# A change to a kernel

A Trainium2 kernel in Tile. Each change is traced through the code before it is run; then its result is given, and at the end why.

## The inputs

From the reference program:

~~~python
D_MODEL = 1024
BATCH = 1
SEQ = 256
DEPTH = 2
GRID_W = 64
Q_BLOCK = 128
N_BRANCHES = 4
BRANCH_WIDTH = 256
A_Q_HEADS = 4
A_KV_HEADS = 2
A_HEAD_DIM = 64
ROPE_THETA = 10000.0
SSM_HEADS = 4
SSM_HEAD_DIM = 64
SSM_GROUPS = 2
SSM_STATE = 128
SSM_CONV = 5
SSM_CHUNK = 128
DIFF_HEADS = 4
DIFF_QK_DIM = 32
DIFF_V_DIM = 64
REL_BUCKETS = 32
REL_MAX_DIST = 128
SGU_GROUPS = 4
SGU_GROUP_DIM = 64
SGU_CHUNK = 128
N_EXPERTS = 16
EC_CAPACITY = 2
D_FF_EXPERT = 1024
PLE_DIM = 256
EPS = 1e-6
IN_SIZES = (
    A_Q_HEADS * A_HEAD_DIM, A_KV_HEADS * A_HEAD_DIM, A_KV_HEADS * A_HEAD_DIM,
    SSM_HEADS * SSM_HEAD_DIM, SSM_HEADS * SSM_HEAD_DIM,
    SSM_GROUPS * SSM_STATE, SSM_GROUPS * SSM_STATE, SSM_HEADS, SSM_HEADS,
    DIFF_HEADS * 2 * DIFF_QK_DIM, DIFF_HEADS * 2 * DIFF_QK_DIM, DIFF_HEADS * DIFF_V_DIM,
    2 * SGU_GROUPS * SGU_GROUP_DIM,
)
IN_WIDTH = sum(IN_SIZES)
CONV_CH = SSM_HEADS * SSM_HEAD_DIM + 2 * SSM_GROUPS * SSM_STATE
~~~

The reference program's inputs, by name, type and shape:

~~~text
x: float32 [1, 256, 1024]
p: float32 [2, 1, 256, 256]
rel_bias: float32 [32, 4]
g_mix: float32 [2, 1024]
w_in: float32 [2, 1024, 2824]
g_qnorm: float32 [2, 64]
g_knorm: float32 [2, 64]
conv_w: float32 [2, 5, 768]
conv_b: float32 [2, 768]
dt_bias_f: float32 [2, 4]
dt_bias_b: float32 [2, 4]
a_log_f: float32 [2, 4]
a_log_b: float32 [2, 4]
d_skip: float32 [2, 4]
g_ssm: float32 [2, 256]
lambda_q1: float32 [2, 32]
lambda_k1: float32 [2, 32]
lambda_q2: float32 [2, 32]
lambda_k2: float32 [2, 32]
g_diff: float32 [2, 64]
g_sgu: float32 [2, 256]
w_spatial: float32 [2, 4, 128, 128]
b_spatial: float32 [2, 4, 128]
w_branch: float32 [2, 4, 256, 1024]
w_branch_gate: float32 [2, 1024, 4096]
w_out: float32 [2, 1024, 1024]
g_moe: float32 [2, 1024]
w_router: float32 [2, 1024, 16]
w_exp_gate: float32 [2, 16, 1024, 1024]
w_exp_up: float32 [2, 16, 1024, 1024]
w_exp_down: float32 [2, 16, 1024, 1024]
g_ple: float32 [2, 1024]
w_ple_gate: float32 [2, 1024, 1024]
w_ple: float32 [2, 256, 1024]
g_final: float32 [1024]
~~~

## The kernel

This version passes the check below. Parts that the changes do not touch are left out, as marked.

~~~python
import collections
import math
from contextlib import ExitStack
import concourse.bass as bass
import concourse.tile as tile
from concourse import mybir
from concourse._compat import with_exitstack
F32 = mybir.dt.float32
F32R = mybir.dt.float32r
AF = mybir.ActivationFunctionType
OP = mybir.AluOpType
AX = mybir.AxisListType
PSUM = bass.MemoryType.PSUM
DRAM = bass.MemoryType.DRAM
L = 2
S = 256
D = 1024
EPS = 1e-6
# ... lines 19 to 22 left out
SPLIT_PRIO = 300
# ... lines 24 to 29 left out
    o, at = {}, 0
# ... lines 31 to 36 left out
SM1, SM1W = offsets([("gmix", 8), ("cw", 30), ("cb", 6), ("gssm", 2), ("gdiff", 1), ("gsgu", 2), ("bsp", 256),
# ... lines 38 to 41 left out
def encoder_kernel(ctx: ExitStack, tc: tile.TileContext, x, w_in, w_bg, w_br, w_out, w_eg, w_eu, w_ed,
                   w_pg, w_ple, sm1, sm2, gfin, cst, ctr, oh, rb, out):
    nc = tc.nc
    cp = ctx.enter_context(tc.tile_pool(name="cp", bufs=1))
# ... lines 46 to 71 left out
    V, A, G, T = (Engine(e, n) for e, n in ((nc.vector, "V"), (nc.scalar, "A"), (nc.gpsimd, "G"), (nc.tensor, "T")))
    def act(o, i, f=AF.Identity, **kw):
        A.activation(o, i, f, **kw)
    def stt(o, a, s, b, op0, op1, **kw):
        V.scalar_tensor_tensor(o, a, s, b, op0=op0, op1=op1, **kw)
    def tts(o, a, s1, s2, op0, op1=None):
        if op1 is None:
            V.tensor_scalar(o, a, s1, None, op0=op0)
        else:
            V.tensor_scalar(o, a, s1, s2, op0=op0, op1=op1)
    def mm_bank():
        return pp.tile([128, 512], F32, tag="mm", name="mm", bufs=4)
    def au_bank():
        return pp.tile([128, 512], F32, tag="au", name="au", bufs=4)
    def m(shape, tag, bufs=1, dt=F32):
        return mp.tile(shape, dt, tag=tag, name=tag, bufs=bufs)
    arena = cp.tile([128, NSLOT * SLOT + 1024], F32, name="arena")
    def cut(base, o, shape):
# ... lines 90 to 92 left out
        elif len(shape) == 3:
            v = v.rearrange("p (a b c) -> p a b c", a=shape[0], b=shape[1])
        return v
    def ar(slot, off, shape):
        return cut(arena, slot * SLOT + off, shape)
# ... lines 98 to 115 left out
    fslot = [ar(i, 0, (SLOT,)) for i in range(NSLOT)]
    WONLY = fslot[12:]
    ring = collections.deque(WONLY)
    RX = {}
    def split_memory(dt):
# ... lines 121 to 123 left out
        RX["xh"], RX["xl"] = t[:, :SLOT], t[:, SLOT:2 * SLOT]
        RX["hi"], RX["lo"] = Rot(t, 2 * SLOT, 3, (1024,)), Rot(t, 2 * SLOT + 3072, 3, (1024,))
    def branch_memory(dt):
# ... lines 127 to 129 left out
        RX["oh"], RX["ol"] = Rot(t, 0, 3, (2, S)), Rot(t, 1536, 1, (2, S))
        RX["ol"].v += r_rows.v
# ... lines 132 to 144 left out
    def done(slot):
        ring.append(slot)
    C = cp.tile([128, CSTW], F32, name="C")
    X = cp.tile([128, 8, S], F32, name="X")
    s1 = cp.tile([128, SM1W], F32, tag="s1", name="s1")
    xv = x.rearrange("(k p) s -> p k s", p=128)
    OHs = ar(7, 1536, (512,))[:32]
# ... lines 152 to 156 left out
    for k in range(0, 8, 4):
        nc.sync.dma_start(w0[:, k:k + 4], w_in[0][:, X0:X0 + 256].rearrange("(k p) n -> p k n", p=128)[:, k:k + 4])
        nc.sync.dma_start(X[:, k:k + 4], xv[:, k:k + 4])
# ... lines 160 to 170 left out
    def load_g2(l):
        v = sm2[l]
        for i in range(2):
            for c in range(2):
                nc.gpsimd.dma_start(g2[64 * i:64 * i + 64, c], bass.AP(
                    tensor=v.tensor, offset=v.offset + SM2["gmoe"][0] + i + c * SM2W, ap=[[2 * SM2W, 64], [2, 4]]))
# ... lines 177 to 186 left out
    ident = cc("id")
    nhalf = cp.tile([128, 16], F32, name="nhalf")
    V.memset(nhalf, -0.5)
    onec = cp.tile([128, 1], F32, name="onec")
    V.memset(onec, 1.0)
    gf = cp.tile([128, 8], F32, name="gf")
    CT = ar(7, 512, (CTRW,))
# ... lines 194 to 199 left out
    rbc = cp.tile([128, S], F32, name="rbc")
    BT = cp.tile([128, 4, 384], F32, name="BT")
    def rel_bias_rows():
        r = []
        for h in range(4):
            ps = au_bank()
            T.matmul(ps, RB[:, h:h + 1].to_broadcast([32, 128]), OHs, start=True, stop=True)
            r.append(r_e().rearrange("p a b -> p (a b)"))
            act(r[h], ps)
        return r
    def rel_bias_tiles():
        scr = dp.tile([4, 128, 512], F32, name="scr")
        for h in range(4):
            G.dma_start(scr[h], bias_rows[h])
            yield
        sa = scr[:]
        G.dma_start(BT, bass.AP(tensor=sa.tensor, offset=sa.offset + 127, ap=[[511, 128], [65536, 4], [1, 384]]))
    def rpow(o, i):
        n = i.shape[-1]
        G.tensor_tensor(o, i, nhalf[:i.shape[0], :n], op=OP.pow)
    class Stat:
        def __init__(self, mem):
            self.sq = cut(mem, 0, (4, 2, S))
            self.ps = None
        def square(self, j):
            act(self.sq[:, j], X[:, 2 * j:2 * j + 2], AF.Square, scale=1.0 / 32)
        def fold(self, j):
            G.tensor_tensor(self.sq[:, 0], self.sq[:, 0], self.sq[:, j], op=OP.add)
        def sum(self, j, last):
            if self.ps is None:
                self.ps = au_bank()
                self.started = False
            for i in range(2):
                for t in range(2):
# ... lines 234 to 242 stand in the diff
    def spread_rstd(rstd, dst):
        ps = au_bank()
        for t in range(2):
            T.matmul(ps[:, t * 128:(t + 1) * 128], rstd[:, t:t + 1].to_broadcast([128, 128]), ident,
                     start=True, stop=True)
        act(dst, ps[:, :S])
    def split(src, shape, prio=SPLIT_PRIO):
        hi = RX["hi"]().rearrange("p (a b) -> p a b", a=shape[0])
        lo = RX["lo"]().rearrange("p (a b) -> p a b", a=shape[0])
        with tc.high_priority(offset=prio):
            act(hi, src)
            V.tensor_tensor(lo, src, hi.bitcast(F32), op=OP.subtract)
        return hi, lo
    def split_x(k, src, g):
        xh, xl = cut(RX["xh"], 0, (8, S)), cut(RX["xl"], 0, (8, S))
        act(xh[:, k], src, scale=g[:, k:k + 1])
        stt(xl[:, k], src, g[:, k:k + 1], xh[:, k].bitcast(F32), OP.mult, OP.subtract)
        return xh, xl
    class Blocks(list):
        def __getitem__(self, i):
            return list.__getitem__(self, i[1] if isinstance(i, tuple) else i)
    def tmm(ps, w, x, K, start=True, stop=True):
        for k in range(K):
            T.matmul(ps, w[0][k], x[0][:, k], start=(start and k == 0), stop=False)
            T.matmul(ps, w[0][k], x[1][:, k], start=False, stop=False)
            T.matmul(ps, w[1][k], x[0][:, k], start=False, stop=(stop and k == K - 1))
    def tchunk(part, ct, ps, xT, start=True, stop=True):
        hi, lo = split(part[:, :, ct * 128:(ct + 1) * 128], (8, 128))
        tmm(ps, [[v[:, k] for k in range(8)] for v in (hi, lo)], xT, 8, start, stop)
    def tslot(wsrc, xT):
        part, slot = load((8, 256), kview(wsrc))
        ps = mm_bank().rearrange("p (i s) -> p i s", i=2)
        for i in range(2):
            tchunk(part, i, ps[:, i], xT)
        done(slot)
        return ps
    def npart(part, k0, K, pss, xT, N):
        xh, xl = xT
        kn = part.shape[1]
        step = 1024 // N
        for a in range(0, kn, step):
            hi, lo = split(part[:, a:a + step], (step, N))
            for kk in range(step):
                k = k0 + a + kk
                for t in range(2):
                    ts = slice(t * 128, (t + 1) * 128)
                    T.matmul(pss[t], xh[:, k, ts], hi[:, kk], start=(k == 0), stop=False)
                    T.matmul(pss[t], xh[:, k, ts], lo[:, kk], start=False, stop=False)
                    T.matmul(pss[t], xl[:, k, ts], hi[:, kk], start=False, stop=(k == K - 1))
# ... lines 292 to 295 left out
    def nchunk512(wsrc, xT):
        pss = [mm_bank(), mm_bank()]
        v = kview(wsrc)
        for a in range(2):
            part, slot = load((4, 512), v[:, 4 * a:4 * a + 4, :])
            npart(part, 4 * a, 8, pss, xT, 512)
            done(slot)
        return pss
    def nchunk256(wsrc, xT):
        pss = [mm_bank()[:, :256], mm_bank()[:, :256]]
        part, slot = load((8, 256), kview(wsrc))
        npart(part, 0, 8, pss, xT, 256)
        done(slot)
        return pss
    def gelu2(v, n):
        w = r_gw()
        act(w, v, AF.Square)
        tts(w, w, 0.044715, 1.0, OP.mult, OP.add)
        V.tensor_tensor(w, w, v, op=OP.mult)
        act(w, w, AF.Tanh, scale=GELU_C)
        stt(v, w, 1.0, v, OP.add, OP.mult)
    def hilo_out(src, scale):
        oh_, ol_ = RX["oh"](), RX["ol"]()
        for ct in range(2):
            sc = scale if not isinstance(scale, bass.AP) else scale[:, ct:ct + 1]
            act(oh_[:, ct], src[:, ct], scale=sc)
            stt(ol_[:, ct], src[:, ct], sc, oh_[:, ct].bitcast(F32), OP.mult, OP.subtract)
        return oh_, ol_
    class Start:
        def __init__(self, l, s1):
            self.g = s1[:, SM1["gmix"][0]:SM1["gmix"][0] + 8]
            self.st = Stat(fslot[11])
            self.p0 = mm_bank()
            if l:
                (self.x, self.xs), self.z = (self.part(l, c) for c in (X0, Z0))
                self.w = [split(self.x[:, :, c * 128:(c + 1) * 128], (8, 128), 0) for c in range(2)]
# ... lines 332 to 334 left out
            self.w = [[RX[n]().rearrange("p (a b) -> p a b", a=8) for n in ("hi", "lo")] for c in range(2)]
        def split_w(self, ks):
            for c, (hi, lo) in enumerate(self.w):
                src = self.x[:, ks, c * 128:(c + 1) * 128]
                act(hi[:, ks], src)
                V.tensor_tensor(lo[:, ks], src, hi[:, ks].bitcast(F32), op=OP.subtract)
# ... lines 341 to 344 left out
        def next_step(self):
            self.zw = split(self.z[0][:, 0:4], (4, 256), 0)
        def split(self, j):
            for k in (2 * j, 2 * j + 1):
                self.xT = split_x(k, X[:, k], self.g)
        def multiply(self, j):
            for k in (2 * j, 2 * j + 1):
                for c in range(2):
                    o, (hi, lo) = self.p0[:, c * 256:(c + 1) * 256], self.w[c]
                    T.matmul(o, hi[:, k], self.xT[0][:, k], start=(k == 0 and c == 0), stop=False)
                    T.matmul(o, hi[:, k], self.xT[1][:, k], start=False, stop=False)
                    T.matmul(o, lo[:, k], self.xT[0][:, k], start=False, stop=(k == 7 and c == 1))
    def mixer(l, s1, s2, first):
# ... lines 358 to 362 left out
        xT = first.xT
# ... lines 364 to 371 left out
        def high(src, shape):
            hi = RX["hi"]().rearrange("p (a b) -> p a b", a=shape[0])
            act(hi, src)
            return hi, RX["lo"]().rearrange("p (a b) -> p a b", a=shape[0]), src
        def low(w):
            V.tensor_tensor(w[1], w[2], w[0].bitcast(F32), op=OP.subtract)
        def t_steps(wsrc, x, result, apart=False):
# ... lines 379 to 387 left out
            def products(i, w):
                if i == 0 or apart:
                    box["ps"] = mm_bank().rearrange("p (i s) -> p i s", i=2)
                tmm(box["ps"][:, 0 if apart else i], [[v[:, k] for k in range(8)] for v in w[:2]], x, 8)
# ... lines 392 to 396 left out
        def n_steps(wsrc, N, result, part=None):
# ... lines 398 to 411 left out
            def products(c, w):
                if c == 0:
                    box["ps"] = [mm_bank()[:, :N], mm_bank()[:, :N]]
                for kk in range(step):
                    k = c * step + kk
                    for t in range(2):
                        ts = slice(t * 128, (t + 1) * 128)
                        o = box["ps"][t]
                        T.matmul(o, xT[0][:, k, ts], w[0][:, kk], start=(k == 0), stop=False)
                        T.matmul(o, xT[0][:, k, ts], w[1][:, kk], start=False, stop=False)
                        T.matmul(o, xT[1][:, k, ts], w[0][:, kk], start=False, stop=(k == 7))
# ... lines 423 to 426 left out
        def conv(c0):
            def result(i, ps):
# ... lines 429 to 431 left out
                V.tensor_tensor(buf[:, 2:258], ps, rbc, op=OP.mult)
                yield
                act(acc, buf[:, 0:256], scale=w[:, ci * 5:ci * 5 + 1], bias=sv("cb")[:, ci:ci + 1])
                act(tmp, buf[:, 1:257], scale=w[:, ci * 5 + 1:ci * 5 + 2])
                G.tensor_tensor(acc, acc, tmp, op=OP.add)
                yield
                for j in range(2, 5):
                    stt(acc, buf[:, j:j + 256], w[:, ci * 5 + j:ci * 5 + j + 1], acc, OP.mult, OP.add)
                yield
                th, o = r_cth(), r_xbc()
                act(th, acc, AF.Tanh, scale=0.5)
                yield
                stt(o, th, 1.0, acc, OP.add, OP.mult)
                xbc[ci] = o
            return result
        z2 = ar(1, 512, (2, S))
        def z_result(ps):
            yield
            for t in range(2):
                act(z2[:, t], ps[t], scale=rstd[:, t:t + 1])
            yield
            th = r_gw().rearrange("p (t c) -> p t c", t=2)
            act(th, z2, AF.Tanh, scale=0.5)
            yield
            stt(z2.rearrange("p t c -> p (t c)"), th.rearrange("p t c -> p (t c)"), 1.0,
                z2.rearrange("p t c -> p (t c)"), OP.add, OP.mult)
        cq, ck, cv = ar(3, 0, (2, S)), ar(3, 512, (2, S)), ar(3, 1024, (2, S))
        def qk(o, scale):
            def result(ps):
                if scale is None:
                    V.tensor_tensor(o, ps, rbc[:, None, :].to_broadcast([128, 2, S]), op=OP.mult)
                else:
                    stt(o, ps, scale, rbc[:, None, :].to_broadcast([128, 2, S]), OP.mult, OP.mult)
                yield
            return result
        def natural(o):
            def result(ps):
                yield
                for t in range(2):
                    act(o[:, t], ps[t], scale=rstd[:, t:t + 1])
# ... lines 472 to 475 left out
        def decays():
            dw = sv("dtw").rearrange("p (k n) -> p k n", k=8)
            V.tensor_tensor(dw, dw,
                            sv("gmix")[:, :, None].to_broadcast([128, 8, 32]), op=OP.mult)
# ... lines 480 to 527 left out
        def scan():
# ... lines 529 to 555 left out
            def decay_rows(i):
# ... lines 557 to 559 left out
                pr = Ps[i] = au_bank()
# ... lines 561 to 571 left out
            def decay(i):
# ... lines 573 to 575 left out
                E_, pr = r_E(), Ps[i]
# ... lines 577 to 581 left out
            def weights(i):
# ... lines 583 to 585 left out
                W_, E_ = r_W(), Es[i]
# ... lines 587 to 590 left out
            def values(h):
                hs = slice(h * 64, (h + 1) * 64)
# ... lines 593 to 725 left out
        def grouped():
# ... lines 727 to 758 left out
            def turned(t):
                ps = mm_bank()
                for i in range(3):
                    T.transpose(ps[:, i * 128:(i + 1) * 128], qr[:, i * 128:(i + 1) * 128], ident)
                yield
                ts = slice(t * 128, (t + 1) * 128)
                act(qT[:, :, ts], ps[:, :256].rearrange("p (r s) -> p r s", r=2))
                act(kT[:, ts], ps[:, 256:384])
                yield
# ... lines 768 to 791 left out
            def exponentials(r):
                for h in (r, r + 2):
# ... lines 794 to 798 left out
                    for qt in range(2):
                        act(e[:, qt], pl[:, qt * 256:(qt + 1) * 256], AF.Exp, scale=0.125, bias=mx[:, qt:qt + 1],
                            accum_out=sm[:, qt:qt + 1])
                    st["e", h] = e, sm
            def scale(r):
                for h in (r, r + 2):
                    e, sm = st["e", h]
                    V.reciprocal(sm, sm)
                    for qt in range(2):
                        tts(e[:, qt], e[:, qt], sm[:, qt:qt + 1], None, OP.mult)
            def turn(r):
                for h in (r, r + 2):
                    ps = st["ps", h] = mm_bank()
                    for kt in range(2):
                        for qt in range(2):
                            T.transpose(ps[:, kt * 256 + qt * 128:kt * 256 + (qt + 1) * 128],
                                        st["e", h][0][:, qt, kt * 128:(kt + 1) * 128], ident)
# ... lines 816 to 826 left out
            stages = (logits, exponentials, scale, turn, spread_out)
# ... lines 828 to 838 left out
        uT, vn = ar(6, 1152, (2, S)), ar(7, 0, (2, S))
        def gelu2(v):
# ... lines 841 to 843 left out
            tts(w, w, 0.044715, 1.0, OP.mult, OP.add)
            V.tensor_tensor(w, w, v, op=OP.mult)
            yield
            act(w, w, AF.Tanh, scale=GELU_C)
            yield
            stt(v, w, 1.0, v, OP.add, OP.mult)
            yield
        def spatial():
# ... lines 852 to 857 left out
            tts(ssd, ssd, 1.0 / 256, 4.0 * EPS, OP.mult, OP.add)
            rpow(ssd, ssd)
            yield
            for t in range(2):
                tts(vn[:, t], vn[:, t], ssd[:, t:t + 1], None, OP.mult)
            yield
            ps = au_bank()
# ... lines 865 to 871 left out
            pd = ar(7, 1536, (2, S))
            for ct in range(2):
                stt(pd[:, ct].rearrange("p (c t) -> p c t", c=2), ps[:, ct * 256:(ct + 1) * 256].rearrange(
                    "p (c t) -> p c t", c=2), sv("gsgu")[:, ct:ct + 1],
                    sv("bsp")[:, None, ct * 128:(ct + 1) * 128].to_broadcast([128, 2, 128]), OP.mult, OP.add)
# ... lines 877 to 883 left out
        mg = ar(11, 0, (8, S))
        TH = {}
        def gates(n, result):
            r = []
            for i in range(4):
                r += t_steps(w_bg[l][:, n * D + i * 256:n * D + (i + 1) * 256], xT, lambda ps, i=i: result(n, i, ps))
            return r
        def gate(n, i, ps):
# ... lines 892 to 894 left out
            V.tensor_tensor(sl, ps, rbc[:, None, :].to_broadcast([128, 2, S]), op=OP.mult)
            yield
            act(sl, sl, AF.Tanh, scale=0.5)
        def widen(n, result):
# ... lines 899 to 907 left out
            def products(c, w):
                box["ps"] = []
                for pr in range(2):
                    ps = mm_bank().rearrange("p (i s) -> p i s", i=2)
                    for i in range(2):
                        cs = slice((pr * 2 + i) * 128, (pr * 2 + i + 1) * 128)
                        tmm(ps[:, i], [[v[:, kk, cs] for kk in range(2)] for v in w[:2]], O[n], 2)
                    box["ps"].append(ps)
            return [(lambda c=c: operands(c), lambda w, c=c: products(c, w), lambda c=c: result(n, c, box["ps"]), n)
                    for c in range(2)]
        def merge(n, c, pss):
            js = [slice(4 * c + 2 * pr, 4 * c + 2 * pr + 2) for pr in range(2)]
            for s_, ps in zip(js, pss):
                o = mg[:, s_] if n == 1 else TH[n][:, s_]
                stt(o, TH[n][:, s_], 1.0, ps, OP.add, OP.mult)
            yield
            if n != 1:
                for s_ in js:
                    G.tensor_tensor(mg[:, s_], mg[:, s_], TH[n][:, s_], op=OP.add)
        def keep(n, c, pss):
# ... lines 928 to 930 left out
            for pr, ps in enumerate(pss):
                act(TH["w"][:, 4 * c + 2 * pr:4 * c + 2 * pr + 2], ps)
        mh = Blocks([RX["oh"].v[i][:, c] for i in range(3) for c in range(2)] +
                    [cut(RX["xh"], 0, (8, S))[:, c] for c in range(2)])
        ml = Blocks([RX["ol"].v[i][:, c] for i in range(3) for c in range(2)] +
                    [cut(RX["xl"], 0, (8, S))[:, c] for c in range(2)])
        def last_gate(n, i, ps):
            yield from gate(n, i, ps)
            yield
            js = slice(2 * i, 2 * i + 2)
            sl, ms = TH[n][:, js], mg[:, js]
            stt(sl, sl, 1.0, TH["w"][:, js], OP.add, OP.mult)
            V.tensor_tensor(ms, ms, sl, op=OP.add)
            h2 = RX["oh"].v[i] if i < 3 else cut(RX["xh"], 0, (2, S))
            l2 = RX["ol"].v[i] if i < 3 else cut(RX["xl"], 0, (2, S))
            act(h2, ms)
            V.tensor_tensor(l2, ms, h2.bitcast(F32), op=OP.subtract)
        gm = s2[:, SM2["gmoe"][0]:SM2["gmoe"][0] + 8]
        wr = s2[:, SM2["wr"][0]:SM2["wr"][0] + 256].rearrange("p (k e) -> p k e", k=8)
        wrg = ar(NSLOT, 0, (8, 32))
        late = {}
        def stream(i, ps):
            if i == 0:
                late["pL"], late["st"] = au_bank(), Stat(fslot[11])
            for ct in (2 * i, 2 * i + 1):
                stt(X[:, ct], ps[:, ct % 2], 0.5, X[:, ct], OP.mult, OP.add)
            yield
            late["st"].square(i)
            if i in (1, 2):
                late["st"].fold(i)
            yield
            if i == 3:
                late["st"].sum(0, False)
                late["st"].sum(3, True)
            for ct in (2 * i, 2 * i + 1):
                T.matmul(late["pL"][(ct % 4) * 32:(ct % 4) * 32 + 32, :S], wrg[:, ct], X[:, ct], start=(ct < 4), stop=(ct >= 4))
        def out_steps():
# ... lines 968 to 988 left out
            def products(c, w):
                if c == 0:
                    box["ps"] = []
                if c < 4:
                    for ct in range(8):
                        if c == 0 and ct % 2 == 0:
                            box["ps"].append(mm_bank().rearrange("p (i s) -> p i s", i=2))
# ... lines 996 to 1003 left out
        def router_weights():
            V.tensor_tensor(wrg, wr, gm[:, :, None].to_broadcast([128, 8, 32]), op=OP.mult)
# ... lines 1006 to 1008 left out
        def more(s, **starts):
            for n, f in starts.items():
                side[len(steps)].append(f)
            steps.extend(s)
        more(n_steps(wl[:, Z0:Z0 + 256], 256, z_result, first.z))
        more(t_steps(wl[:, B0:B0 + 256], xT, conv(2), True), decays=decays)
        more(t_steps(wl[:, CQ0:CQ0 + 256], xT, qk(cq, 32.0 ** -0.5)), scan=scan)
        if l == 0:
            side[3].append(rel_bias_tiles)
            side[12].append(load_s2)
        more(t_steps(wl[:, C0:C0 + 256], xT, conv(4), True))
        more(t_steps(wl[:, CK0:CK0 + 256], xT, qk(ck, None)))
        more(n_steps(wl[:, CV0:CV0 + 256], 256, natural(cv)))
        more(n_steps(wl[:, A0:A0 + 512], 512, natural(aq)))
        more(t_steps(wl[:, U0:U0 + 256], xT, qk(uT, None)))
        more(n_steps(wl[:, V0:V0 + 256], 256, natural(vn)))
        more(gates(1, gate))
        more(gates(2, gate))
        more(widen(1, merge))
        more(gates(0, gate))
        more(widen(2, merge))
        more(widen(0, merge), router_weights=router_weights)
        more(widen(3, keep))
        more(gates(3, last_gate))
        more(out_steps())
        for n, f in ((14, differential), (17, grouped), (21, spatial)):
            side[n].append(f)
        ahead = 2
        done(first.xs)
        first.st.sum(0, True)
        rstd = first.st.rstd()
        w = {0: first.zw, 1: steps[1][0]()}
        low(w[1])
        fresh, running, sides = [], [], []
        def advance(gens):
            return [g for g in gens if next(g, advance) is not advance]
        late_vector = 0.0
        for c in range(len(steps) + 1):
            v0, t0 = held["V"], held["T"]
            fresh = advance(fresh)
            new = c + ahead
            if new < len(steps):
                w[new] = steps[new][0]()
            if c < len(steps):
                need = steps[c][3] if len(steps[c]) > 3 else None
                if need is not None:
                    while need not in O:
                        sides = advance(sides)
                steps[c][1](w[c])
            running, fresh = advance(running + fresh), []
            if c == len(steps):
                break
            g = steps[c][2]()
            if g is not None:
                fresh.append(g)
            if c == 0:
                spread_rstd(rstd, rbc)
                fresh += [conv(0)(i, first.p0[:, i * 256:(i + 1) * 256]) for i in range(2)]
            sides += [f() for f in side.pop(c, [])]
            kept = []
            for g in sides:
                if late_vector + held["V"] - v0 + 1.1 - (held["T"] - t0) > SLACK:
                    kept.append(g)
# ... lines 1072 to 1081 left out
        return late["pL"], late["st"]
    def moe(l, s2, pL, st, following):
# ... lines 1084 to 1089 left out
        rstd = st.rstd()
        psl = au_bank()
        for t in range(2):
            T.matmul(psl[:, t * NE:(t + 1) * NE], Lg[:, t * 128:(t + 1) * 128], cr("sel").bitcast(F32)[:, :NE], start=True, stop=True)
        ring.extend([fslot[9], fslot[10]])
        wide = split_memory(F32) + branch_memory(F32)
        Xn = cut(wide[3], 0, (2, D))
        for t in range(2):
            for k in range(0, 8, 4):
                pt = mm_bank()
                for kk in range(4):
                    T.transpose(pt[:, kk * 128:(kk + 1) * 128], X[:, k + kk, t * 128:(t + 1) * 128], ident)
# ... lines 1102 to 1108 left out
        V.tensor_reduce(mx, psl[:, :2 * NE].rearrange("p (t e) -> p t e", t=2), axis=AX.X, op=OP.max)
        stt(mx, mx, -1.0, rstd, OP.mult, OP.mult)
        for t in range(2):
            act(lg[:, t], psl[:, t * NE:(t + 1) * NE], AF.Exp, scale=rstd[:, t:t + 1], bias=mx[:, t:t + 1],
                accum_out=sm[:, t:t + 1])
        V.reciprocal(sm, sm)
        V.tensor_tensor(lg, lg, sm[:, :, None].to_broadcast([128, 2, NE]), op=OP.mult)
        ps = au_bank()
        for t in range(2):
            T.transpose(ps[:NE, t * 128:(t + 1) * 128], lg[:, t], ident)
        aT = r_aT()[:NE]
        V.tensor_copy(aT, ps[:NE, :S])
        for _ in range(CAP // 8):
# ... lines 1122 to 1126 left out
        ps = au_bank()
        for t in range(2):
            T.transpose(ps[:, t * NE:(t + 1) * NE], aT[:, t * 128:(t + 1) * 128], ident[:NE, :NE])
        sel = m([128, 2 * NE], "sel", 1, F32R)
        self_ = sel.bitcast(F32)
        tts(sel, ps[:, :2 * NE], 0.0, None, OP.is_lt)
        ps = au_bank()
# ... lines 1134 to 1137 left out
        stt(slot1, ps[:, :2 * NE], 1.0, self_, OP.add, OP.mult)
# ... lines 1139 to 1141 left out
        def jcb(v):
            return v.rearrange("p (j cb) -> p cb j", cb=2)[:, :, :, None].to_broadcast([128, 2, 4, CAP])
        def block(v, k):
            return v[:, k % 2, k // 2]
        def gather(e):
            a, o = r_a(), r_o()
            col = slot1.rearrange("p (t e) -> p t e", t=2)[:, :, e:e + 1].to_broadcast([128, 2, CAP])
            V.tensor_tensor(a, cc("io")[:, None, :].to_broadcast([128, 2, CAP]), col, op=OP.is_equal)
            V.tensor_tensor(o, a, rstd[:, :, None].to_broadcast([128, 2, CAP]), op=OP.mult)
            ps = au_bank()
            for t in range(2):
                for j in range(4):
                    T.matmul(ps[j * 32:(j + 1) * 32, :S], o[:, t], Xn[:, t, j * S:(j + 1) * S], start=(t == 0), stop=(t == 1))
            xn = r_xn()
            act(xn, ps[:, :S])
            ps = au_bank()
            for cb in range(2):
                T.transpose(ps[:, cb * 128:(cb + 1) * 128], xn[:, cb::2], ident)
            v = r_xe()
            V.tensor_tensor(v, ps[:, :S].rearrange("p (cb j s) -> p cb j s", cb=2, j=4),
                            g2[:, :, :, None].to_broadcast([128, 2, 4, CAP]), op=OP.mult)
# ... lines 1163 to 1171 stand in the diff
        def ple_mul():
            pTh, pTl = cut(RX["xh"], 0, (2, S)), cut(RX["xl"], 0, (2, S))
            pT = sv("pT").rearrange("p (c s) -> p c s", c=2)
            act(pTh, pT)
            V.tensor_tensor(pTl, pT, pTh.bitcast(F32), op=OP.subtract)
# ... lines 1177 to 1188 stand in the diff
            take(blocks)
            for i in range(4):
                pgw.append(load((2, 1024), kview(w_pg[l])[:, 2 * i:2 * i + 2], blocks[i]))
# ... lines 1192 to 1211 stand in the diff
            if e is None:
                act(h, ps)
                V.tensor_tensor(l_, ps, h.bitcast(F32), op=OP.subtract)
            else:
                af = AF_[:, e:e + 1]
                act(h, ps, scale=af)
                stt(l_, ps, af, h.bitcast(F32), OP.mult, OP.subtract)
            return h, l_
        def spread(oE, y, pss, start, stop):
            for cb in range(2):
                for j in range(4):
                    js, cs = slice(j * 32, (j + 1) * 32), slice(cb * 128, (cb + 1) * 128)
# ... lines 1224 to 1229 stand in the diff
            ps = au_bank()
            for cb in range(2):
                T.transpose(ps[:, cb * 128:(cb + 1) * 128], y[:, cb * 128:(cb + 1) * 128], ident)
            yT = r_yT()
            V.tensor_tensor(yT, ps[:, :S].rearrange("p (cb j s) -> p cb j s", cb=2, j=4), jcb(gp), op=OP.mult)
            yield None
            pcr = au_bank()
            for k in range(8):
                for j in range(4):
                    T.matmul(pcr[j * 32:(j + 1) * 32, :S], block(yT, k), pgw[k // 2][0][:, k % 2, j * 256:(j + 1) * 256],
                             start=(k == 0), stop=(k == 7))
            yield halves(pcr[:, :S])
        def tokens(e):
            ps = au_bank()
            for t in range(2):
                for j in range(4):
                    T.matmul(ps[j * 32:(j + 1) * 32, t * 128:(t + 1) * 128], OH[e][:, t], ident, start=True, stop=True)
            for t in range(2):
                for j in range(4):
                    T.matmul(ps[j * 32:(j + 1) * 32, S:S + 1], OH[e][:, t], lg[:, t, e:e + 1], start=(t == 0), stop=(t == 1))
            oE = r_oE()
            V.tensor_copy(oE, ps[:, :S])
            tts(AF_[:, e:e + 1], ps[:, S:S + 1], 0.5, None, OP.mult)
            return oE
        def expert(e, between):
            pgu = au_bank()
            for i, wsrc in enumerate((w_eg, w_eu)):
                v = pview(wsrc[l, e])
                for a in range(4):
                    wt, slot = load((2, 1024), v[:, a])
                    for kk in range(2):
                        k = 2 * a + kk
                        for j in range(4):
                            T.matmul(pgu[j * 32:(j + 1) * 32, i * 256:(i + 1) * 256], block(XE[e], k),
                                     wt[:, kk, j * 256:(j + 1) * 256], start=(k == 0), stop=(k == 7))
                    done(slot)
                    if i == 0 and a == 2:
                        oE = tokens(e)
                    between(e, 4 * i + a)
            hd = r_hd()
            act(hd, pgu[:, :256], AF.Tanh, scale=0.5)
            stt(hd, hd, 1.0, pgu[:, :256], OP.add, OP.mult)
            V.tensor_tensor(hd, hd, pgu[:, 256:], op=OP.mult)
            ps = au_bank()
            for cb in range(2):
                T.transpose(ps[:, cb * 128:(cb + 1) * 128],
                            hd[:, cb::2] if e < NE - 1 else hd[:, cb * 128:(cb + 1) * 128], ident)
            hT = r_hT().rearrange("p (cb j s) -> p cb j s", cb=2, j=4)
            V.tensor_copy(hT, ps[:, :S].rearrange("p (cb j s) -> p cb j s", cb=2, j=4))
            if e < NE - 6:
                gather(e + 1)
            elif e == NE - 6:
# ... lines 1282 to 1284 left out
            return hT, oE
        def down(e, hT, between):
            pdn = au_bank()
            v = pview(w_ed[l, e])
            for a in range(4):
                wt, slot = load((2, 1024), v[:, a])
                for kk in range(2):
                    k = 2 * a + kk
                    for j in range(4):
                        T.matmul(pdn[j * 32:(j + 1) * 32, :256], block(hT, k), wt[:, kk, j * 256:(j + 1) * 256],
                                 start=(k == 0), stop=(k == 7))
                done(slot)
                if a < 3:
                    between(e, 8 + a)
            return pdn[:, :S]
        def add_rows(y, oE, bank):
            pss = [bank().rearrange("p (i s) -> p i s", i=2) for j in range(4)]
            spread(oE, y, pss, True, True)
            for j in range(4):
                Xv = X[:, 2 * j:2 * j + 2]
                V.tensor_tensor(Xv, Xv, pss[j], op=OP.add)
        late = {}
        def between(e, n):
            if (e, n) in ((13, 4), (13, 6), (13, 8), (13, 9), (13, 10), (14, 1), (14, 3), (14, 5)):
                next(late["main"])
# ... lines 1310 to 1316 stand in the diff
                take([fslot[i] for i in (0, 8, 1, 2)])
            if e == NE - 4:
                split_memory(F32R)
                ple_mul()
            if e == NE - 3:
                late["main"] = ple_main()
                next(late["main"])
            pinned[0] = e == NE - 1
            hT, oE = expert(e, between)
            if e == NE - 1:
                break
            pdn = down(e, hT, between)
            y = halves(pdn, e)
            if e >= NE - 3:
                late["rows"] = through_gate(e, pdn)
                next(late["rows"])
                late["oE"] = oE
            add_rows(y, oE, au_bank if e >= NE - 3 else mm_bank)
        st = Stat(fslot[1])
        v = kview(w_ed[l, NE - 1])
        pcr = au_bank()
        r_yT2 = rot(2, 256, 2, (2, CAP))
        r_yh, r_yl = Rot(RX["xh"], 0, 2, (S,)), Rot(RX["xh"], 512, 2, (S,))
        af = AF_[:, NE - 1:NE]
        Y = {}
        def rows_of(j):
            wt, slot = load((8, 256), v[:, :, j * 256:(j + 1) * 256])
            pdn = au_bank()[:, :S]
            for k in range(8):
                T.matmul(pdn[(k % 4) * 32:(k % 4) * 32 + 32], block(hT, k), wt[:, k], start=(k < 4), stop=(k >= 4))
            done(slot)
            h, l_ = r_yh(), r_yl()
            act(h, pdn, scale=af)
            stt(l_, pdn, af, h.bitcast(F32), OP.mult, OP.subtract)
            Y[j] = h, l_
        def take_up(j):
            ps = au_bank()
            px = au_bank().rearrange("p (i s) -> p i s", i=2)
            for i, y in enumerate(Y[j]):
                for cb in range(2):
                    cs = slice(cb * 128, (cb + 1) * 128)
                    T.matmul(px[:, cb], y[:, cs], oE, start=(cb == 0 and i == 0), stop=(cb == 1 and i == 1))
                    T.matmul(ps[:, cb * 32:(cb + 1) * 32], y[:, cs], cr("sel"), start=(cb == 0 and i == 0),
                             stop=(cb == 1 and i == 1))
            yT = r_yT2()
            V.tensor_tensor(yT, ps[:, :64].rearrange("p (cb s) -> p cb s", cb=2),
                            gp[:, 2 * j:2 * j + 2, None].to_broadcast([128, 2, 32]), op=OP.mult)
            Xv = X[:, 2 * j:2 * j + 2]
            V.tensor_tensor(Xv, Xv, px, op=OP.add)
# ... lines 1366 to 1371 stand in the diff
                    T.matmul(pcr[i * 32:(i + 1) * 32, :S], yT[:, cb], pgw[k // 2][0][:, k % 2, i * 256:(i + 1) * 256],
                             start=(k == 0), stop=(k == 7))
        rows_of(0)
        for j in range(4):
# ... lines 1376 to 1404 stand in the diff
            done(slot)
        return nxt
    class End:
        def __init__(self):
            self.st = Stat(fslot[11])
            self.o = ar(2, 0, (8, S))
        def split(self, j):
            for k in (2 * j, 2 * j + 1):
                act(self.o[:, k], X[:, k], scale=gf[:, k:k + 1])
        def multiply(self, j):
            self.st.sum(j, j == 3)
        def next_step(self):
            pass
    s2 = smalls2(0)
    split_memory(F32R)
    pinned[0] = True
    bias_rows = rel_bias_rows()
    first = Start(0, s1)
    for j in range(4):
        if j % 2 == 0:
            first.split_w(slice(2 * j, 2 * j + 4))
        first.split(j)
        first.st.square(j)
        first.multiply(j)
        if j:
            first.st.fold(j)
    first.next_step()
    for l in range(L):
        ring = collections.deque([v for v in ring if any(v is w for w in WONLY)])
        assert len(ring) == len(WONLY) - 2
        pL, st = mixer(l, s1, s2, first)
        pinned[0] = False
        if l + 1 < L:
            s1 = smalls(l + 1, G)
        first = moe(l, s2, pL, st, (lambda: Start(l + 1, s1)) if l + 1 < L else End)
        if l + 1 < L:
            s2 = smalls2(l + 1)
    spread_rstd(first.st.rstd(), rbc)
    ov = out.rearrange("(k p) s -> p k s", p=128)
    for k in range(0, 8, 2):
        o = first.o[:, k:k + 2]
        V.tensor_tensor(o, o, rbc[:, None, :].to_broadcast([128, 2, S]), op=OP.mult)
        nc.sync.dma_start(ov[:, k:k + 2], o)
_OUTS = [((1024, 256), 'float32')]
def _constants():
# ... lines 1450 to 1466 left out
    ar = (pos // 64).astype(np.float32)[:, None] * freqs[None, :]
    ac = (pos % 64).astype(np.float32)[:, None] * freqs[None, :]
    cos = np.concatenate([np.cos(ar), np.cos(ar), np.cos(ac), np.cos(ac)], 1)
    sin = np.concatenate([-np.sin(ar), np.sin(ar), -np.sin(ac), np.sin(ac)], 1)
# ... lines 1471 to 1482 left out
def _lay_out(inputs):
    import numpy as np
    f = {k: np.asarray(v) for k, v in inputs.items()}
    s1 = np.zeros((L, 128, SM1W), np.float32)
    s2 = np.zeros((L, 128, SM2W), np.float32)
# ... lines 1488 to 1492 left out
    for l in range(L):
        put(s1, SM1, "gmix", l, cols(f["g_mix"][l]))
        put(s1, SM1, "cw", l, f["conv_w"][l].reshape(5, 6, 128).transpose(2, 1, 0).reshape(128, 30))
        put(s1, SM1, "cb", l, cols(f["conv_b"][l]))
# ... lines 1497 to 1524 left out
def kernel(**inputs):
# ... lines 1526 to 1532 left out
    for name, a in _lay_out(inputs):
        a = _np.ascontiguousarray(a)
        arrays[f"in_{name}_dram"] = a
        args.append(nc.dram_tensor(f"in_{name}_dram", a.shape, _mybir.dt.from_np(a.dtype), kind="ExternalInput").ap())
    for i, (shape, dtype) in enumerate(_OUTS):
        dt = _mybir.dt.from_np(_np.dtype(dtype))
        args.append(nc.dram_tensor(f"out_{i}_dram", shape, dt, kind="ExternalOutput").ap())
# ... lines 1540 to 1544 left out
~~~

## The check

Each version is built for the chip and then run in the instruction-level simulator with its race detector on. The run must end, and the outputs must be finite and agree with the reference within bounds. A version can fail by a data race, a semaphore race, a deadlock, NaN or inf, wrong values, a read of memory that it has not written, or a refusal by the build. The simulator fills memory that was never written with NaN and refuses most reads of bytes that still belong to an earlier tile. Tile gives a tile its slot at its first write; tiles of one tag take their slots in the order in which the code first writes them, while other ready work may be reordered; a deadlock over slots is found when the kernel is built.

## Change 1, to the kernel above

~~~diff
--- before.py
+++ after.py
@@ -234,9 +234,12 @@
                     T.matmul(self.ps[:, t:t + 1], self.sq[:, j, i, t * 128:(t + 1) * 128], onec,
                              start=not self.started, stop=(last and i == 1 and t == 1))
                     self.started = True
-        def rstd(self):
+        def rstd(self, half=False):
             ms = m([128, 2], "ss", 2)
-            tts(ms, self.ps[:, :2], EPS, None, OP.add)
+            if half:
+                tts(ms, self.ps[:, :2], 4.0, 4.0 * EPS, OP.mult, OP.add)
+            else:
+                tts(ms, self.ps[:, :2], EPS, None, OP.add)
             r = m([128, 2], "rstd", 2)
             rpow(r, ms)
             return r
@@ -1163,9 +1166,9 @@
             XE[e], OH[e] = v, a
         gather(0)
         ring.extend(wide[:3] + wide[4:])
-        pw = ar(8, 0, (8, S))
+        pw = ar(8, 0, (2, D))
         pgw = []
-        Z = ar(0, 0, (8, S))
+        Z = ar(0, 0, (2, D))
         zp = []
         gp = sv("gple")
         r_y, r_yT = rot(2, 0, 1, (S,)), rot(2, 256, 2, (2, 4, CAP))
@@ -1177,12 +1180,14 @@
             wv, slot = load((2, 1024), kview(w_ple[l]))
             for c in range(2):
                 hi, lo = split(wv[:, :, c * 512:(c + 1) * 512], (2, 512))
-                for pr in range(2):
-                    ps = mm_bank().rearrange("p (i s) -> p i s", i=2)
-                    for i in range(2):
-                        cs = slice((pr * 2 + i) * 128, (pr * 2 + i + 1) * 128)
-                        tmm(ps[:, i], [[v[:, kk, cs] for kk in range(2)] for v in (hi, lo)], (pTh, pTl), 2)
-                    act(pw[:, c * 4 + pr * 2:c * 4 + pr * 2 + 2], ps, scale=0.5)
+                for t in range(2):
+                    ts = slice(t * 128, (t + 1) * 128)
+                    ps = mm_bank()
+                    for kk in range(2):
+                        T.matmul(ps, pTh[:, kk, ts], hi[:, kk], start=(kk == 0), stop=False)
+                        T.matmul(ps, pTh[:, kk, ts], lo[:, kk], start=False, stop=False)
+                        T.matmul(ps, pTl[:, kk, ts], hi[:, kk], start=False, stop=(kk == 1))
+                    act(pw[:, t, c * 512:(c + 1) * 512], ps, scale=0.5)
             done(slot)
         def ple_main():
             blocks = [v for v in ring if not any(v is w for w in WONLY)][:4]
@@ -1192,20 +1197,17 @@
             for k in range(8):
                 xT = split_x(k, X[:, k], gp)
             yield
-            for i in range(4):
-                ps = mm_bank().rearrange("p (i s) -> p i s", i=2)
-                for j in range(2):
-                    cs = slice(i * 256 + j * 128, i * 256 + (j + 1) * 128)
-                    hi, lo = (RX[n]().rearrange("p (a b) -> p a b", a=8) for n in ("hi", "lo"))
-                    with tc.high_priority(offset=SPLIT_PRIO):
-                        for a in range(4):
-                            act(hi[:, 2 * a:2 * a + 2], pgw[a][0][:, :, cs])
-                            V.tensor_tensor(lo[:, 2 * a:2 * a + 2], pgw[a][0][:, :, cs],
-                                            hi[:, 2 * a:2 * a + 2].bitcast(F32), op=OP.subtract)
-                    tmm(ps[:, j], [[v[:, k] for k in range(8)] for v in (hi, lo)], xT, 8, j == 0, False)
-                    if j:
-                        zp.append(ps)
-                    yield
+            zp.extend(mm_bank() for _ in range(4))
+            for k in range(8):
+                hi, lo = split(pgw[k // 2][0][:, k % 2:k % 2 + 1], (1, 1024))
+                for h in range(2):
+                    hs = slice(h * 512, (h + 1) * 512)
+                    for t in range(2):
+                        ts, ps = slice(t * 128, (t + 1) * 128), zp[2 * h + t]
+                        T.matmul(ps, xT[0][:, k, ts], hi[:, 0, hs], start=(k == 0), stop=False)
+                        T.matmul(ps, xT[0][:, k, ts], lo[:, 0, hs], start=False, stop=False)
+                        T.matmul(ps, xT[1][:, k, ts], hi[:, 0, hs], start=False, stop=False)
+                yield
         def halves(ps, e=None):
             o = r_yhl()
             h, l_ = o[:, 0], o[:, 1]
@@ -1224,6 +1226,13 @@
                     for i in range(2):
                         T.matmul(pss[j][:, cb], y[i][js, cs], oE[js, :], start=(start and cb == 0 and i == 0),
                                  stop=(stop and cb == 1 and i == 1))
+        def spread_z(oE, y, stop):
+            for t in range(2):
+                for j in range(4):
+                    js, cs = slice(j * 32, (j + 1) * 32), slice((j % 2) * 256, (j % 2 + 1) * 256)
+                    for i in range(2):
+                        T.matmul(zp[j // 2 * 2 + t][:, cs], oE[js, t * 128:(t + 1) * 128], y[i][js, :], start=False,
+                                 stop=(stop and j % 2 == 1 and i == 1))
         def through_gate(e, pdn):
             y = r_y()
             act(y, pdn, scale=AF_[:, e:e + 1])
@@ -1310,7 +1319,7 @@
             elif (e, n) in ((14, 0), (15, 1)):
                 late["yc"] = next(late["rows"])
             elif (e, n) in ((14, 7), (15, 3)):
-                spread(late["oE"], late["yc"], zp, False, False)
+                spread_z(late["oE"], late["yc"], False)
         for e in range(NE):
             if e == NE - 5:
                 take(wide[:5])
@@ -1366,6 +1375,8 @@
             st.square(j)
             if j in (1, 2):
                 st.fold(j)
+            if j == 3:
+                st.sum(0, False)
             for cb in range(2):
                 k = 2 * j + cb
                 for i in range(4):
@@ -1376,29 +1387,33 @@
             if j < 3:
                 rows_of(j + 1)
             take_up(j)
-        st.sum(0, False)
+        G.tensor_tensor(m([128, 2], "ss", 2), onec.to_broadcast([128, 2]), nhalf[:, :2], op=OP.pow)
         st.sum(3, True)
         yc = halves(pcr[:, :S])
-        rstd = st.rstd()
-        spread(oE, yc, zp, False, True)
+        rstd = st.rstd(True)
+        spread_z(oE, yc, True)
         nxt = following()
-        spread_rstd(rstd, rbc)
+        def turned(i):
+            ps = au_bank()
+            for cb in range(2):
+                for t in range(2):
+                    T.transpose(ps[:, cb * 256 + t * 128:cb * 256 + (t + 1) * 128],
+                                Z[:, t, i * 256 + cb * 128:i * 256 + (cb + 1) * 128], ident)
+            Xv = X[:, 2 * i:2 * i + 2]
+            V.tensor_tensor(Xv, Xv, ps.rearrange("p (c s) -> p c s", c=2), op=OP.add)
         for i in range(7):
             if i < 4:
-                z = Z[:, 2 * i:2 * i + 2]
-                V.tensor_tensor(z, zp[i], rbc[:, None, :].to_broadcast([128, 2, S]), op=OP.mult)
-                act(z, z, AF.Tanh, scale=0.5)
+                cs, bs = slice(i * 256, (i + 1) * 256), slice((i % 2) * 256, (i % 2 + 1) * 256)
+                for t in range(2):
+                    act(Z[:, t, cs], zp[i // 2 * 2 + t][:, bs], AF.Tanh, scale=rstd[:, t:t + 1])
+                stt(Z[:, :, cs], Z[:, :, cs], 1.0, pw[:, :, cs], OP.add, OP.mult)
+                turned(i)
             if 1 <= i < 5:
-                js = slice(2 * i - 2, 2 * i)
-                stt(Z[:, js], Z[:, js], 1.0, pw[:, js], OP.add, OP.mult)
-                V.tensor_tensor(X[:, js], Z[:, js], X[:, js], op=OP.add)
-            if 2 <= i < 6:
-                nxt.split(i - 2)
-                nxt.st.square(i - 2)
-                if i > 2 and l + 1 < L:
-                    nxt.st.fold(i - 2)
-            if i >= 3:
-                nxt.multiply(i - 3)
+                nxt.split(i - 1)
+                nxt.st.square(i - 1)
+                if i > 1 and l + 1 < L:
+                    nxt.st.fold(i - 1)
+                nxt.multiply(i - 1)
             if i == 5:
                 nxt.next_step()
         for w_, slot in pgw:
~~~

### Trace

1. The hunks, in order.
- `rstd(half)`: a branch writes `ms = 4*ps + 4*EPS`, tags "ss" and "rstd", two slots each.
- `pw` (slot 8) and `Z` (slot 0) become `(2, D)`, still 2048 floats per partition.
- `ple_mul`: one "mm" bank per `(c, t)`, tokens on partitions, copied to `pw[:, t, c*512:...]`.
- `ple_main`: four "mm" banks `zp[2*h+t]`, opened at k == 0, eight trips, `split` shape `(1, 1024)`.
- New `spread_z`: sixteen matmuls with 32-partition operands into `zp`, `start=False`.
- `between` calls `spread_z` at (14, 7) and (15, 3).
- `take_up`: `st.sum(0, False)` moves inside at j == 3.
- Tail: a GpSimd `pow` into a new "ss" tile, `rstd(True)`, `spread_z(oE, yc, True)`, `turned(i)` on "au" banks, no `spread_rstd`, `nxt` steps moved to i-1.

2. Is the halved rstd right? The old path formed `tanh(0.5 * zp * rstd)`. With `nhalf` at -0.5, `(4*ms + 4*EPS)^-0.5 = 0.5 * rstd`. `self.ps[:, t]` has the tokens of block t on partitions, as `zp[...+t]` now has, so `scale=rstd[:, t:t + 1]` matches row for row. Only the new `act` reads the tail's `rstd`.

3. `ple_mul`. Stationary `pTh[:, kk, ts]` is [128, 128], moving `hi[:, kk]` is [128, 512], output one full bank. Trip c=0, t=0 fills `pw[:, 0, 0:512]`; trip c=1, t=1 fills `pw[:, 1, 512:1024]`. The sum over kk holds hi·hi, hi·lo and lo·hi, opened by `start=(kk == 0)`. All of `pw` is written. Each bank is copied out before the tag wraps.

4. `ple_main`. Do the yields match the callers? One yield follows `split_x`, taken by `next(late["main"])` at e = 13; eight remain, and `between` lists eight pairs, (13,4) to (14,5). `pgw[k // 2][0][:, k % 2:k % 2 + 1]` is row block k of `w_pg`: k=0 is `pgw[0]` block 0, k=7 is `pgw[3]` block 1. At (13,4), k=0 writes `zp[0..3]` whole with `start=True`, so every written-bit is set. The tag has `bufs=4`; e = 12 used `mm_bank` in `add_rows` and released all four, and e >= 13 uses `au_bank`. The slots suffice.

5. Is `zp` ready before `spread_z`? The first call is at (14,7), after k=7 at (14,5). Every bank was opened at (13,4), so `start=False` adds.

6. Values of `spread_z`. `pcr[j*32:(j+1)*32, :S]` holds slot rows against output columns `j*256:(j+1)*256`. `oE[js, t*128:(t+1)*128]` is [32 slots, 128 tokens], and `y[i][js, :]` is [32, 256]. The product is tokens by 256 columns. Column block j lies in half `j // 2` at offset `(j % 2) * 256`, which is `zp[j // 2 * 2 + t][:, cs]`. The arithmetic is correct, and both operands start at partition 32j as a row tile requires.

7. Do two row tiles meet in one bank? The old `spread` sent row tile j to `pss[j]`, a bank of its own. The new order for t=0 is:
- j=0, i=0 and 1: operands at partitions 0-31, output `zp[0][:, 0:256]`.
- j=1, i=0 and 1: partitions 32-63, output `zp[0][:, 256:512]`.
- j=2: partitions 64-95, `zp[2][:, 0:256]`.
- j=3: partitions 96-127, `zp[2][:, 256:512]`.

For t=1 the same pairs land in `zp[1]` and `zp[3]`. Each output covers 128 partitions, so all four quadrants of the bank are shared. The matmul (j=0, i=1) is followed directly on TensorE by (j=1, i=0). The Trainium skill, "TensorE: Matmul & The Clock Gate", says matmuls on distinct row groups run concurrently, a few nanoseconds apart; starting and ending in program order does not prevent overlap. The Trainium skill, "PSUM — Partial Sum Buffer", says different row tiles may not access one bank at once, that software must synchronise them, and that such a pair raised the collision error at four or more columns. Here each writes 256.

8. Does any line separate the pair? The columns are disjoint, 0:256 against 256:512, and a different address in the same bank and quadrant still collides. Both instructions are on TensorE and write the same tile, for which Tile gives queue order only. No dependency, manual edge or other-engine access stands between j=0 and j=1; `oE` and `y` are complete before either needs a late wait, since `halves` writes `h` and `l_` across all partitions. The wrapper `Engine` is left out. The printed lines give an unordered bank conflict, first at (14,7), again at (15,3) and in the tail.

9. The moved `st.sum(0, False)`. `fold(1)` and `fold(2)` ran in earlier `take_up` calls, so `sq[:, 0]` is final at j == 3. Its "au" bank now opens earlier. At that point `pcr` is live, `px` was just read by the add into `Xv`, `ps` by `yT`, and `rows_of(3)` released `pdn` at j = 2. At most `pcr`, `ps`, `px` and `st.ps` are four, equal to `bufs=4`, and none waits on a later write.

10. The added `pow`. It reads `onec` and `nhalf`, both set by `V.memset`, both in SBUF, which GpSimd may use. Its "ss" tile has no reader and takes one of two slots; `ms` takes the other. Whether a broadcast input is accepted here, the Trainium skill does not say; the line affects no value.

11. The tail loop. At i=0 `act` reads `zp[0][:, 0:256]` and `zp[1][:, 0:256]`; at i=3, `zp[2]` and `zp[3]` at 256:512. `turned(i)` transposes `Z[:, t, i*256 + cb*128:...]` into `ps` at `cb*256 + t*128`, feature block `2i + cb`, and adds to `X[:, 2i:2i + 2]`. `nxt.split(i - 1)` follows `turned(i - 1)`.

12. Does `Start.p0` deadlock on "mm"? It is first written at i=1 by `multiply(0)`. `zp[0]` and `zp[1]` are last read by the `act` pair of i=1, written just before, which needs only `spread_z` and `rstd`. `turned(1)` precedes the multiply on TensorE. A slot frees without a cycle. For `End`, `multiply(j)` sums all four squares unfolded, j = 0 to 3, into one "au" bank beside `turned`'s.

13. The dropped `spread_rstd`. The next readers of `rbc` are in `mixer`, after its own `spread_rstd` at c == 0, and in the final output loop, after `spread_rstd(first.st.rstd(), rbc)`. Nothing reads a stale copy.

14. Weighing. Values, slots and written-bits close in steps 2 to 6 and 9 to 13. The open fault is step 7: row tiles 0 and 1, and 2 and 3, write one PSUM bank back to back with nothing between them. It follows from the loop order, not from a rare schedule. The forecast is a PSUM bank conflict, reported as a data race, first in `spread_z` at (14,7) of layer 0 on `zp[0]`.

Verdict before the run: it fails with a data race (chance of passing: 17 in 100).

### Result

The version failed with a data race.

~~~text
PsumBankConflict: PSUM bank conflict (core 0): PE WRITE(mm_5291) and the earlier PE WRITE(mm_5291) both use PSUM bank 4, partitions 0-31, and nothing orders them: the earlier instruction is PE instruction #4063 and engine PE is only synchronized with PE instructions through #4021. PSUM collision: two Tensor Engine matmuls from different row tiles (stationary operands at SBUF partitions 0 and 32, tiling mode 32x128) write the same PSUM bank quadrant (partitions 0-127 and 0-127) without ordering. The PE array runs different row tiles of one tiling mode concurrently; on trn2 this is NRT error 1004 (PSUM_COLLISION) at 4 or more fp32 columns per matmul and silently wrong sums at 1-2 columns.
Prior Instruction I-5637 :  PE Matmult wait:S[DVE_49]>=576 out=[dt.float32@mm_5291_set:[[512, 128], [1, 256]]] in=[dt.float32r@rows_67_set+768:[[1024, 32], [1, 256]], dt.float32r@rows_67_set+256:[[1024, 32], [1, 128]]] start_tensor_calc=False stop_tensor_calc=False tile_size=(32, 128) tile_position=(0, 0) 
Current Instruction I-5638 :  PE Matmult out=[dt.float32@mm_5291_set+256:[[512, 128], [1, 256]]] in=[dt.float32r@rows_67_set+33280:[[1024, 32], [1, 256]], dt.float32r@rows_67_set+33024:[[1024, 32], [1, 128]]] start_tensor_calc=False stop_tensor_calc=False tile_size=(32, 128) tile_position=(32, 0) 
~~~

## Trying a fix

Step 7 of the trace already found this fault: I-5637 and I-5638 are its (j=0, i=1) and (j=1, i=0), at stationary partitions 0 and 32, both writing mm_5291 in bank 4. The repair gives each row tile its own bank, in all three `spread_z` calls, so `ple_main` and the tail must adopt that layout.

~~~diff
--- before.py
+++ after.py
@@ -1201,9 +1201,9 @@
             for k in range(8):
                 hi, lo = split(pgw[k // 2][0][:, k % 2:k % 2 + 1], (1, 1024))
-                for h in range(2):
-                    hs = slice(h * 512, (h + 1) * 512)
+                for h in range(4):
+                    hs = slice(h * 256, (h + 1) * 256)
                     for t in range(2):
-                        ts, ps = slice(t * 128, (t + 1) * 128), zp[2 * h + t]
-                        T.matmul(ps, xT[0][:, k, ts], hi[:, 0, hs], start=(k == 0), stop=False)
+                        ts, ps = slice(t * 128, (t + 1) * 128), zp[h][:, t * 256:(t + 1) * 256]
+                        T.matmul(ps, xT[0][:, k, ts], hi[:, 0, hs], start=(k == 0 and t == 0), stop=False)
                         T.matmul(ps, xT[0][:, k, ts], lo[:, 0, hs], start=False, stop=False)
                         T.matmul(ps, xT[1][:, k, ts], hi[:, 0, hs], start=False, stop=False)
@@ -1230,8 +1230,8 @@
             for t in range(2):
                 for j in range(4):
-                    js, cs = slice(j * 32, (j + 1) * 32), slice((j % 2) * 256, (j % 2 + 1) * 256)
+                    js, cs = slice(j * 32, (j + 1) * 32), slice(t * 256, (t + 1) * 256)
                     for i in range(2):
-                        T.matmul(zp[j // 2 * 2 + t][:, cs], oE[js, t * 128:(t + 1) * 128], y[i][js, :], start=False,
-                                 stop=(stop and j % 2 == 1 and i == 1))
+                        T.matmul(zp[j][:, cs], oE[js, t * 128:(t + 1) * 128], y[i][js, :], start=False,
+                                 stop=(stop and t == 1 and i == 1))
         def through_gate(e, pdn):
             y = r_y()
@@ -1404,7 +1404,7 @@
         for i in range(7):
             if i < 4:
-                cs, bs = slice(i * 256, (i + 1) * 256), slice((i % 2) * 256, (i % 2 + 1) * 256)
+                cs = slice(i * 256, (i + 1) * 256)
                 for t in range(2):
-                    act(Z[:, t, cs], zp[i // 2 * 2 + t][:, bs], AF.Tanh, scale=rstd[:, t:t + 1])
+                    act(Z[:, t, cs], zp[i][:, t * 256:(t + 1) * 256], AF.Tanh, scale=rstd[:, t:t + 1])
                 stt(Z[:, :, cs], Z[:, :, cs], 1.0, pw[:, :, cs], OP.add, OP.mult)
                 turned(i)
~~~

Row tile j now writes only `zp[j]`, in every call, so no two row tiles meet in a bank. The count stays at four "mm" banks. At k == 0 the t=0 matmul clears the bank's bits and t=1 overwrites its own half, as `Start.multiply` does with `c`. Tail reads match column block i. Remaining risks are faults after (14, 7) that the first stop hid, such as the tail's values, or the new "au" order. Chance of passing: 86 in 100.

The patched version passed the check.

The run confirms values and order as simulated, with no bank conflict, through the tail; it was not run on a chip. The patch cures the fault, since row tile j writes only `zp[j]`. Token-major `zp`, `pw` and `Z` stay. It gives up the 512-column matmuls of `ple_main`: each k now issues 24 of 256 columns instead of 12. `ple_mul` keeps its 512-column matmuls. No hunk was tested alone.

## Why change 1 failed

The rule stands in the Trainium skill, "PSUM — Partial Sum Buffer": matmuls from different row tiles must not write one bank quadrant at the same time, and software has to order them. Before the change, `spread` used the same 32-row operands but sent tile j to `pss[j]`, a bank of its own.

By that page, a chip would raise error 1004 at these 256 columns (not run on a chip).

The trace in hindsight. Step 7 decided it, and the conclusion of step 8 held: nothing orders the pair. Its remark that `oE` and `y` are complete before either matmul needs a late wait does not fit the message: I-5637 carries `wait:S[DVE_49]>=576`. That wait comes before I-5637 and does not hold I-5638 until I-5637 has ended.

Step 8 rested on the left-out `Engine` wrapper and `r_yhl`; the result shows that they added no ordering. Step 4 rested on the left-out `load` and `kview`. Step 10 left the broadcast `pow` open; the build accepted it. The slots of steps 9 and 12 do not deadlock, since the failing version was built and a slot deadlock shows at build. The message does not name call (14, 7) or layer 0; both are likely. The first run stopped before the tail. The patched version ran it and passed, which bears out the halved rstd of step 2 and the transposes of step 11, with the `zp` reads of step 11 changed to the new layout.

To carry over. When a change reroutes matmuls whose operands are slices of fewer than 128 partitions, list the output bank for each row tile: two row tiles of one tiling mode that write one PSUM bank quadrant can collide even at disjoint columns unless something orders them, and queue order on TensorE alone does not.
